# A change to a kernel

A Trainium2 kernel in raw Bass. Each change is traced through the code before it is run; then its result is given, and at the end why.

## The inputs

From the reference program:

~~~python
D_MODEL = 1024
BATCH = 1
SEQ = 512
DEPTH = 2
DEC_BATCH = 1
DEC_SEQ = 64
PAST_LEN = 512
CHUNK = 64
N_META = 16
Q_BLOCK = 128
N_EVEN = (DEPTH + 1) // 2
N_ODD = DEPTH // 2
HG_HEADS = 4
HG_DK = 128
HG_DV = 128
HG_QK = HG_HEADS * HG_DK
HG_VO = HG_HEADS * HG_DV
FOX_HEADS = 4
FOX_DH = 128
FOX_W = FOX_HEADS * FOX_DH
FOX_FORGET_INIT = 2.0
EVEN_IN = 2 * HG_QK + 2 * HG_VO + 3 * FOX_W + FOX_HEADS
EVEN_OUT = HG_VO + FOX_W
MLA_HEADS = 8
MLA_Q_LORA = 512
MLA_KV_LORA = 256
MLA_NOPE = 128
MLA_ROPE = 64
MLA_V = 128
ODD_IN = MLA_Q_LORA + MLA_KV_LORA + MLA_ROPE
ROPE_BASE = 10000.0
N_EXPERTS = 16
N_GROUPS = 4
EXPERTS_PER_GROUP = N_EXPERTS // N_GROUPS
TOP_K = 2
D_EXPERT = 256
ALPHA = (2 * DEPTH) ** 0.25
BETA = (8 * DEPTH) ** -0.25
LN_EPS = 1e-5
RMS_EPS = 1e-6
kernel_name = 'hybrid_streaming_encoder_step'
~~~

The reference program's inputs, by name, type and shape:

~~~text
x_prompt: float32 [1, 512, 1024]
x_sample: float32 [1, 64, 1024]
state_hgrn2: float32 [1, 1, 4, 128, 128]
cache_fox_k: float32 [1, 1, 512, 4, 128]
cache_fox_v: float32 [1, 1, 512, 4, 128]
cache_fox_logf: float32 [1, 1, 512, 4]
cache_mla_ckv: float32 [1, 1, 512, 256]
cache_mla_kpe: float32 [1, 1, 512, 64]
meta_tokens: float32 [16, 1024]
even_w_in: float32 [1, 1024, 3588]
hg_lb_logits: float32 [3, 512]
hg_norm_g: float32 [1, 4, 128]
fox_forget_bias: float32 [1, 4]
even_w_out: float32 [1, 1024, 1024]
mla_w_in: float32 [1, 1024, 832]
mla_q_norm_g: float32 [1, 512]
mla_kv_norm_g: float32 [1, 256]
mla_w_uq: float32 [1, 512, 1536]
mla_w_uk: float32 [1, 256, 8, 128]
mla_w_uv: float32 [1, 256, 8, 128]
mla_w_out: float32 [1, 1024, 1024]
ln_mix_g: float32 [2, 1024]
ln_mix_b: float32 [2, 1024]
ln_ffn_g: float32 [2, 1024]
ln_ffn_b: float32 [2, 1024]
router_w: float32 [1024, 16]
router_bias: float32 [16]
moe_w_gate: float32 [2, 16, 1024, 256]
moe_w_up: float32 [2, 16, 1024, 256]
moe_w_down: float32 [2, 16, 256, 1024]
~~~

## The kernel

This version passes the check below. Parts that the changes do not touch are left out, as marked.

~~~python
from contextlib import ExitStack
import numpy as np
import concourse.bass as bass
from concourse import mybir
F32 = mybir.dt.float32
BF16 = mybir.dt.bfloat16
I32 = mybir.dt.int32
ALU = mybir.AluOpType
ACT = mybir.ActivationFunctionType
AX = mybir.AxisListType.X
D = 1024
KD = D // 128
SEQ, NS, NM, PAST = 512, 64, 16, 512
TILES = [128, 128, 128, 128, NS + NM]
NT = len(TILES)
TOK = sum(TILES)
PAD = 128 * NT
META0 = SEQ + NS
HH, FH, MH = 4, 4, 8
DH = 128
QL, KVL, NOPE, ROPE = 512, 256, 128, 64
NE, DE = 16, 256
# ... lines 23 to 28 left out
NOV = 9
NSLOTS = (NE + NOV) * 128
# ... lines 31 to 85 left out
    def __init__(self, sem, keys, step=1):
        self.sem = sem
        self.at = {k: (n + 1) * step for n, k in enumerate(keys)}
        self.total = len(self.at) * step
# ... lines 90 to 93 left out
        self.eng, self.sem, self.n = eng, sem, 0
# ... lines 95 to 104 left out
def build_step(nc, const_where, consts, a, o):
# ... lines 106 to 108 left out
    y_all = nc.dram_tensor("y_rows", [NSLOTS, D], F32).ap()
    y_rows = [y_all, y_all]
    ctx = ExitStack()
    with ctx:
        def sb(name, shape, dt=F32):
            return ctx.enter_context(nc.sbuf_tensor(name, shape, dt))
        def sem(name):
            return ctx.enter_context(nc.semaphore(name))
        def signal(name, keys, step=1):
            return Signal(sem(name), keys, step)
        n_f32 = const_where["lev"][0]
        n_all = consts.shape[1]
        cst = sb("cst", [128, n_f32])
        cstb = sb("cstb", [128, n_all - n_f32], BF16)
        identb = sb("identb", [128, 128], BF16)
        iotab = sb("iotab", [128, 128], BF16)
        def const(name):
            lo, hi = const_where[name]
            return cst[:, lo:hi] if lo < n_f32 else cstb[:, lo - n_f32:hi - n_f32]
        ident, reset = const("ident"), const("reset")
# ... lines 129 to 132 left out
        xT = sb("xT", [128, KD, TOK])
        mixT = sb("mixT", [128, 4, TOK])
        ring = sb("ring", [128, 6 * SLOT])
        xr = sb("xr", [128, 2, D])
# ... lines 137 to 149 left out
        psum = [ctx.enter_context(nc.psum_tensor(f"pair{p}", [128, 1024], F32)) for p in range(4)]
# ... lines 151 to 153 left out
            def take(self, words):
                v = arena[:, self.n:self.n + words]
                self.n += words
                assert self.n <= ARENA, self.n
                return v
        r0 = Region()
        fq = r0.take(4 * TOK).rearrange("p (h t) -> p h t", h=4)
        fkT = r0.take(4 * TOK).rearrange("p (h t) -> p h t", h=4)
        hg_start = r0.n
        hv = r0.take(NT * 512).rearrange("p (i n) -> p i n", i=NT)
        hgate = r0.take(NT * 512).rearrange("p (i n) -> p i n", i=NT)
        qk = r0.take(2 * 2 * PAD).rearrange("p (b s t) -> p b s t", b=2, s=2)
        bn = r0.take(2 * 2 * PAD).rearrange("p (b s t) -> p b s t", b=2, s=2)
        x_in = arena[:, r0.n:r0.n + NT * D].rearrange("p (i n) -> p i n", i=NT)
# ... lines 168 to 179 left out
        consts_in = arena[:, 0:n_all - n_f32]
        r1 = Region(hg_start)
        fv = r1.take(NT * 512).rearrange("p (i n) -> p i n", i=NT)
        kpT = r1.take(4 * PAST).rearrange("p (h t) -> p h t", h=4)
        vp = r1.take(4 * 512).rearrange("p (j n) -> p j n", j=4)
        fks = r1.take(2 * 512).rearrange("p (b n) -> p b n", b=2)
        kps = r1.take(4 * 512).rearrange("p (b n) -> p b n", b=4)
# ... lines 187 to 193 stand in the diff
        probs = r1.take(2 * 592).rearrange("p (b t) -> p b t", b=2)
        diag = r1.take(2 * 128).rearrange("p (b t) -> p b t", b=2)
        pT = r1.take(2 * 640).rearrange("p (b t) -> p b t", b=2)
        r2 = Region()
        cqT = r2.take(4 * TOK).rearrange("p (k t) -> p k t", k=4)
# ... lines 199 to 228 left out
        lb, omlb, tl = col(4), col(4), col(12).rearrange("p (j c) -> p j c", j=3)
# ... lines 230 to 233 left out
        fb4 = col(1)
# ... lines 235 to 260 left out
        pair_of = {}
        alt = [0]
        def ticket(key, pair=None):
            if pair is None:
                pair = alt[0] % 2
# ... lines 266 to 290 stand in the diff
                ticket(("fk", i))
# ... lines 292 to 298 stand in the diff
            if i == 0:
                ticket(("nf", h, 0))
                ticket(("nf", h, 1))
            ticket(("S", n))
            ticket(("PT", n), 2 + n % 2)
# ... lines 304 to 337 left out
        class Pairs:
            def __init__(self, what):
                self.of = [signal(f"pair{p}_{what}", order[p]) for p in range(4)]
            def sem(self, key):
                return self.of[pair_of[key]].sem
            def __getitem__(self, key):
                return self.of[pair_of[key]][key]
        pe_full = Pairs("full")
        ps_free = Pairs("free")
        before = {}
# ... lines 348 to 350 left out
        def claim(pe, key):
            if key in before:
                pe.wait_ge(*ps_free[before[key]])
            return psum[pair_of[key]]
        def filled(eng, key):
            eng.wait_ge(*pe_full[key])
            return psum[pair_of[key]]
        class Written:
            def __init__(self, key_of):
# ... lines 360 to 373 stand in the diff
        v_sb = Written(lambda i: ("v", i))
        g_exp = signal("gate_exp_written", list(range(NT)))
        g_sb = signal("gate_written", list(range(NT)))
        q_sb = Written(lambda h: ("q", h))
        f_exp = signal("f_exp_written", list(range(HH)))
# ... lines 379 to 397 left out
        zero_st = signal("overflow_rows_zeroed", ["all"], 16 * NOV)
# ... lines 399 to 469 left out
        w_in_d = a["even_w_in"][0].rearrange("(k p) n -> p k n", p=128)
        mi_d = a["mla_w_in"][0].rearrange("(k p) n -> p k n", p=128)
        items = []
        def item(name, slot, nslots, src, last):
# ... lines 474 to 486 stand in the diff
        item("uk", 4, 1, a["mla_w_uk"][0].rearrange("(k p) h d -> p k (h d)", p=128), ("knp", 1, 3))
        item("uv", 5, 1, a["mla_w_uv"][0].rearrange("(k p) h d -> p k (h d)", p=128), ("mv", 1, 8))
        item("uq", 0, 3, a["mla_w_uq"][0].rearrange("(k p) n -> p k n", p=128), ("qn", 1, 3))
        item(("wo", 1, 0), 3, 2, wo_d[1][:, :, 0:512], ("wo", 1, 4))
        item(("wo", 1, 1), 0, 2, wo_d[1][:, :, 512:1024], ("wo", 1, 4))
        w_in = [signal(f"weights_loaded{s}", [it[0] for it in items if it[1] == s], 16) for s in range(6)]
        w_ff = sb("w_ff", [128, KD, 4])
        def weights(pe, name):
            it = next(x for x in items if x[0] == name)
            pe.wait_ge(*w_in[it[1]][name])
            return it[5]
# ... lines 498 to 528 left out
        def _(sp):
            def load_item(n):
                name, slot, _, src, _, view = items[n]
                for last in earlier_users(n):
                    sp.wait_ge(*pe_full[last])
                sp.dma_start(view, src).then_inc(w_in[slot].sem, 16)
            def load_expert(l, e):
                gu, dn = expert_place(e)
                s = we_in[e % 4].sem
# ... lines 538 to 543 stand in the diff
                last_att = 19 if l == 0 else N_ATT - 1
                sp.wait_ge(*oT_ps[last_att])
                if l == 0:
                    sp.wait_ge(*fv_st["all"])
                    for b in range(2):
                        sp.wait_ge(fk_st[b].sem, fk_st[b].total)
                    sp.wait_ge(*st_hg["all"])
                    sp.wait_ge(*lf_st["all"])
                else:
                    for b in range(2):
                        sp.wait_ge(mi_st[b].sem, mi_st[b].total)
                load_expert(l, 2)
                load_expert(l, 3)
                sp.wait_ge(*pe_full[("wo", l, 4)])
                load_expert(l, 0)
                load_expert(l, 1)
                for e in range(NE):
                    if e + 4 < NE:
                        sp.wait_ge(*dn_ps[(l, e)])
                        load_expert(l, e + 4)
                    sp.wait_ge(*y_sa[(l, e)])
                    sp.wait_ge(*y_sd[(l, e)])
                    sp.dma_start(y_rows[l][128 * e:128 * e + 128, :], yb[:, e % 2, :]).then_inc(y_st[e % 2].sem, 16)
# ... lines 567 to 570 left out
                sp.wait_ge(*ix_sb[l])
                count = sp.value_load(ovi[0:1, 0:1], min_val=0, max_val=NOV)
                with sp.Fori(0, NOV) as b:
                    with sp.If(count > b):
                        sp.wait_ge(*dn_ps[(l, 14)])
                        sp.wait_ge(mk["id"], b + 1)
                        sp.sem_inc(mk["turn"], 1)
# ... lines 578 to 586 left out
                        sp.wait_ge(mk["y"], b + 1)
                        sp.dma_start(y_rows[l][bass.ds(b * 128 + NE * 128, 128), :], yb[:, 0, :]
                                     ).then_inc(mk["st"], 16)
                        sp.wait_ge(mk["st"], b * 16 + 16)
                        sp.sem_inc(mk["turn"], 1)
# ... lines 592 to 594 left out
            for s in (st_hg, fv_st, lf_st, *fk_st, *mi_st, *x_st, *y_st):
                sp.wait_ge(s.sem, s.total)
        @block.gpsimd
        def _(pool):
            zrow = xr[:, 1, :]
            pool.memset(zrow, 0.0).then_inc(c_pool, 1)
# ... lines 601 to 608 stand in the diff
                    pool.wait_ge(*b_sb[h])
                if u >= 2:
                    pool.wait_ge(*pe_full[("A", u - 2)])
                for n, L in enumerate(LEVELS):
                    both, mid = pairs(bn[:, h % 2, 0, 128 * i:128 * i + 128], L)
# ... lines 614 to 619 stand in the diff
            pool.wait_ge(st_hg.sem, 32)
            pool.wait_ge(*og_sb[19])
            pool.wait_ge(*ogT_ps[19])
            pool.dma_start(vp, a["cache_fox_v"][0, 0].rearrange("(j p) h d -> p j (h d)", p=128)).then_inc(past_in.sem, 16)
            pool.dma_start(kps, a["cache_fox_k"][0, 0].rearrange("(j p) h d -> p j (h d)", p=128)).then_inc(past_in.sem, 16)
            pool.dma_start(lf[0:4, 0:PAST], a["cache_fox_logf"][0, 0].rearrange("t h -> h t"),
                           allow_slow_non_contiguous=True).then_inc(past_in.sem, 16)
            def store_rows(i, tile, prompt, sample, sm):
                for (lo, hi), dst in row_dst(i, prompt, sample):
                    pool.dma_start(dst, tile[lo:hi, :]).then_inc(sm, 16)
# ... lines 630 to 634 left out
            for i in range(NT):
                pool.wait_ge(*fv_sb[i])
                store_rows(i, fv[:, i, :], v2[0], v2[1], fv_st.sem)
            pool.wait_ge(*lf_sb["x"])
            fp = flf_prompt[0, 0].rearrange("t h -> h t")
            pool.dma_start(fp[:, NM:NM + SEQ], lf[0:4, PAST:PAST + SEQ], allow_slow_non_contiguous=True).then_inc(lf_st.sem, 16)
            pool.dma_start(fp[:, 0:NM], lf[0:4, PAST + META0:PAST + TOK], allow_slow_non_contiguous=True).then_inc(lf_st.sem, 16)
            pool.dma_start(flf_sample[0, 0].rearrange("t h -> h t"), lf[0:4, PAST + SEQ:PAST + META0],
                           allow_slow_non_contiguous=True).then_inc(lf_st.sem, 16)
            def load_residual(s, i):
# ... lines 645 to 649 left out
                if s == 0:
                    if i < 4:
                        pool.dma_start(xr[:, b, :], xf[0][128 * i:128 * i + 128, :]).then_inc(xr_in[b].sem, 16)
                    else:
                        pool.dma_start(xr[0:NS, b, :], xf[1][:, :]).then_inc(xr_in[b].sem, 16)
# ... lines 655 to 729 left out
            pool.dma_start(pst[:, :, 0:256], a["cache_mla_ckv"][0, 0].rearrange("(j p) n -> p j n", p=128)).then_inc(pastm_in.sem, 16)
            for c in range(2):
                pool.dma_start(pst[:, :, 256 + 64 * c:320 + 64 * c],
                               a["cache_mla_kpe"][0, 0].rearrange("(j p) n -> p j n", p=128)).then_inc(pastm_in.sem, 16)
# ... lines 734 to 741 left out
        def _(pe):
            def transpose_tile(s, i, src):
# ... lines 744 to 747 left out
                last.then_inc(pe_full.sem(("T", s, i)), 1)
            def to_tokens(key, i, w, n, chunks=KD, src=None, sl=None):
# ... lines 750 to 754 left out
                last.then_inc(pe_full.sem(key), 1)
            def to_features(key, w, src, ncol):
                ps = claim(pe, key)
                chunks = src.shape[1]
                for lo in range(0, ncol, 512):
                    hi = min(lo + 512, ncol)
                    for k in range(chunks):
# ... lines 762 to 774 stand in the diff
            def unit_a(u):
                h, i = units[u]
                P, c0 = TILES[i], 128 * i
                pe.wait_ge(*gm_sb[u])
                ps = claim(pe, ("A", u))
                n0 = 1 if i == 4 else 0
                for n in range(n0, NL):
                    pe.matmul(ps[0:P, 128 * n:128 * n + P], gbuf[:, u % 2, n, 0:P], gbuf[:, u % 2, n, 0:P],
                              start=True, stop=True)
                pe.matmul(ps[0:P, 896:896 + P], qk[:, h % 2, 0, c0:c0 + P], qk[:, h % 2, 1, c0:c0 + P],
                               start=True, stop=True).then_inc(pe_full.sem(("A", u)), 1)
            def unit_b(u):
                h, i = units[u]
                P, c0, hc = TILES[i], 128 * i, slice(128 * h, 128 * h + 128)
                pe.wait_ge(*qe_sb[h])
                if u > 0:
                    pe.wait_ge(*kdT_sb[u - 1])
                pe.transpose(kdT_bank[0:P, :], kd[:, h % 2, c0:c0 + P], ident).then_inc(kdT_ps.sem, 1)
                pe.wait_ge(*a_sb[u])
                if u > 0:
                    pe.wait_ge(*og_sb[u - 1])
                    pe.wait_ge(*s_sb[u - 1])
                oo = o_bank
                if i == 4:
                    pe.wait_ge(*state_in["all"])
                    pe.matmul(oo[NS:P, :], asb[0:P, u % 2, NS:P], hv[0:P, i, hc], start=True, stop=True)
                    pe.matmul(oo[0:NS, :], asb[0:P, u % 2, 0:NS], hv[0:P, i, hc], start=True, stop=False)
                    last = pe.matmul(oo[0:NS, :], qe[:, h % 2, SEQ:META0], ss_[:, h, :], start=False, stop=True)
                else:
                    pe.matmul(oo[0:P, :], asb[0:P, u % 2, 0:P], hv[0:P, i, hc], start=True, stop=False)
                    last = pe.matmul(oo[0:P, :], qe[:, h % 2, c0:c0 + P], sp_[:, h, :], start=False, stop=True)
                last.then_inc(o_ps.sem, 1)
                pe.wait_ge(*kdT_sb[u])
                if i == 4:
                    pe.matmul(s_bank[:, 0:128], kdT[NS:NS + NM, u % 2, :], hv[NS:NS + NM, 4, hc], start=True, stop=True)
                    last = pe.matmul(s_bank[:, 128:256], kdT[0:NS, u % 2, :], hv[0:NS, 4, hc], start=True, stop=True)
                else:
                    last = pe.matmul(s_bank[:, 0:128], kdT[0:P, u % 2, :], hv[0:P, i, hc], start=True, stop=True)
                last.then_inc(s_ps.sem, 1)
            def unit_c(u):
                P = TILES[units[u][1]]
                pe.wait_ge(*og_sb[u])
                if u > 0:
                    pe.wait_ge(*ogT_sb[u - 1])
# ... lines 819 to 847 stand in the diff
                if i < NT:
                    fk_step(i)
                j = i - 1
                P = TILES[j]
                pe.wait_ge(*fk_sb[j])
                ps = claim(pe, ("fkt", j))
                for h in range(4):
                    last = pe.transpose(ps[:, 128 * h:128 * h + P], fks[0:P, j % 2, 128 * h:128 * h + 128], ident[0:P, 0:P])
                last.then_inc(pe_full.sem(("fkt", j)), 1)
# ... lines 857 to 864 stand in the diff
                for h in range(4):
                    last = pe.transpose(ps[:, 128 * h:128 * h + 128], kps[:, j, 128 * h:128 * h + 128], ident)
                last.then_inc(pe_full.sem(("kp", j)), 1)
            def att_scores(n):
                kind, h, i = att_units[n]
# ... lines 870 to 890 left out
                last.then_inc(pe_full.sem(("S", n)), 1)
# ... lines 892 to 903 left out
            def att_values(n):
                kind, h, i = att_units[n]
# ... lines 906 to 919 left out
            def attention(first, last):
                for n in range(first, last + 2):
                    if n < last:
                        kind, h, i = att_units[n]
                        if kind == "fox" and i == 0:
                            for s in range(2):
                                ps = claim(pe, ("nf", h, s))
                                lo = 512 - 512 * s
# ... lines 928 to 958 left out
                    last.then_inc(pe_full.sem(("wo", l, i)), 1)
# ... lines 960 to 1122 left out
            for i in range(NT):
# ... lines 1124 to 1130 left out
                last.then_inc(pe_full.sem(("qp", i)), 1)
# ... lines 1132 to 1136 left out
            for g in range(2):
# ... lines 1138 to 1142 left out
                for j in range(9):
# ... lines 1144 to 1149 left out
                    last.then_inc(pe_full.sem(("mv", g, j)), 1)
# ... lines 1151 to 1153 left out
                pe.wait_ge(*kn_sb[(g, 3)])
                pe.wait_ge(*knp_sb[(g, 3)])
                attention(20 + 20 * g, 40 + 20 * g)
            out_and_experts(1)
        @block.scalar
# ... lines 1159 to 1173 stand in the diff
            act.dma_start(rbias, a["router_bias"].partition_broadcast(128)).then_inc(vec_in.sem, 16)
            act.dma_start(w_ff[:, :, :], w_in_d[:, :, 3584:3588]).then_inc(vec_in.sem, 16)
            def evac_tile(s, i):
                P, key = TILES[i], ("T", s, i)
                ps = filled(act, key)
                copy(xT[:, :, 128 * i:128 * i + P], ps[:, :].rearrange("p (k t) -> p k t", k=KD)[:, :, 0:P]).then_inc(ps_free.sem(key), 1)
            for i in range(0, NT, 2):
# ... lines 1181 to 1208 stand in the diff
                if h >= 2:
                    act.wait_ge(*s_sb[5 * (h - 2) + 4])
                act.activation(qe[:, b, :], bn[:, b, 1, :], ACT.Exp)
                for i, (lo, hi) in enumerate([(128 * i, 128 * i + 128) for i in range(4)]
                                             + [(SEQ, META0), (META0, TOK)]):
                    last = bn[:, b, 1, hi - 1:hi]
                    act.activation(ebl[:, b, i:i + 1], last, ACT.Exp)
                    e = act.activation(kd[:, b, lo:hi], bn[:, b, 0, lo:hi], ACT.Exp, bias=last)
                e.then_inc(eb_sb.sem, 1)
            def decays(u):
                act.wait_ge(*d_sb[u])
                act.activation(gbuf[:, u % 2, :, :], gbuf[:, u % 2, :, :], ACT.Exp).then_inc(de_sb.sem, 1)
            def unit_b(u):
                h, i = units[u]
                P, b = TILES[i], u % 2
                act.wait_ge(*kdT_ps[u])
                if u >= 2:
                    act.wait_ge(*s_ps[u - 2])
                copy(kdT[0:P, b, :], kdT_bank[0:P, :]).then_inc(kdT_sb.sem, 1)
                act.wait_ge(*o_ps[u])
                if u >= 2:
                    act.wait_ge(*og_sb[u - 2])
                st = hstat[0:P, 2 * b:2 * b + 1]
                chain(act.activation(junk[0:P, 0:128], o_bank[0:P, :], ACT.Square, accum_out=st))
                chain(act.activation(st, st, ACT.Ln, scale=1.0 / DH, bias=eps_rms[0:P]))
                act.activation(hstat[0:P, 2 * b + 1:2 * b + 2], st, ACT.Exp, scale=-0.5).then_inc(o_rs.sem, 1)
            def unit_c(u):
                h, i = units[u]
                P = TILES[i]
                act.wait_ge(*ogT_ps[u])
                copy(mixT[:, h, 128 * i:128 * i + P], ogT_bank[:, 0:P]).then_inc(ogT_sb.sem, 1)
            def copy_scaled(dst, key, n, scale):
                act.mul(dst, filled(act, key)[:, 0:n], scale).then_inc(ps_free.sem(key), 1)
            def fk_copy(i):
                P, key = TILES[i], ("fk", i)
                if i == 0:
                    act.wait_ge(*st_hg["all"])
                    act.wait_ge(*og_sb[19])
                    act.wait_ge(*ogT_ps[19])
                if i >= 2:
# ... lines 1249 to 1277 stand in the diff
                    fk_copy(i)
                j, P = i - 1, TILES[i - 1]
                key = ("fkt", j)
                copy(fkT[:, :, 128 * j:128 * j + P],
                          filled(act, key)[:, 0:512].rearrange("p (h t) -> p h t", h=4)[:, :, 0:P]).then_inc(ps_free.sem(key), 1)
            for i in range(NT):
                P, key = TILES[i], ("fv", i)
                copy(fv[0:P, i, :], filled(act, key)[0:P, 0:512]).then_inc(ps_free.sem(key), 1)
            act.wait_ge(*lf_x["x"])
            chain(act.activation(l2[0:4, :], l2[0:4, :], ACT.Exp, scale=-1.0))
            act.activation(l2[0:4, :], l2[0:4, :], ACT.Ln, bias=one[0:4]).then_inc(lf_l.sem, 1)
            for j in range(4):
                key = ("kp", j)
                copy(kpT[:, :, 128 * j:128 * j + 128], filled(act, key)[:, 0:512].rearrange("p (h t) -> p h t", h=4)).then_inc(ps_free.sem(key), 1)
            def att_exp(n):
                kind, _, i = att_units[n]
# ... lines 1294 to 1302 left out
                else:
                    if n >= 2:
                        act.wait_ge(*pe_full[("PT", n - 2)])
# ... lines 1306 to 1328 left out
            def out_and_experts(l):
# ... lines 1330 to 1342 left out
                for e in range(NE + 1):
                    if e < NE:
# ... lines 1345 to 1347 left out
                        lo = 512 * (e % 2)
# ... lines 1349 to 1393 left out
            for j in range(NT):
                P, key = TILES[j], ("qt", j)
                act.mul(qpT[:, :, 128 * j:128 * j + P],
                             filled(act, key)[:, 0:512].rearrange("p (k t) -> p k t", k=4)[:, :, 0:P], SC_MLA).then_inc(ps_free.sem(key), 1)
            for g in range(2):
# ... lines 1399 to 1405 left out
                if g == 0:
                    for b in range(2):
                        act.wait_ge(mi_st[b].sem, mi_st[b].total)
                    act.wait_ge(*pe_full[("qt", 4)])
                for j in range(9):
                    P, key = (TILES[j] if j < 5 else 128), ("mv", g, j)
                    copy(mv_[0:P, j, :], filled(act, key)[0:P, 0:512]).then_inc(ps_free.sem(key), 1)
# ... lines 1413 to 1415 left out
        def _(dve):
            chain = Chain(dve, c_dve)
            tt, ts, stt, copy = dve.tensor_tensor, dve.tensor_scalar, dve.scalar_tensor_tensor, dve.tensor_copy
            def bc(v, n):
                return v.unsqueeze(len(v.shape)).to_broadcast(list(v.shape) + [n])
            dve.memset(eps_rms, RMS_EPS)
            dve.memset(eps_ln, LN_EPS)
            dve.memset(one, 1.0)
# ... lines 1424 to 1440 stand in the diff
            chain(dve.tensor_reduce(se4, tl.rearrange("p j c -> p c j"), AX, ALU.add))
# ... lines 1442 to 1448 stand in the diff
                chain(dve.reciprocal(hgate[0:P, i, :], hgate[0:P, i, :]))
                tt(hgate[0:P, i, :], hgate[0:P, i, :], hgn[0:P, :], ALU.mult).then_inc(g_sb.sem, 1)
            def f_steps(h):
                b = h % 2
                f0, f1, f2 = (ft[:, n, 0:TOK] for n in range(3))
                dve.wait_ge(*ps_free[("f", h)])
                chain(ts(f1, f0, 1e37, 1.0, ALU.min, ALU.add))
                chain(dve.reciprocal(f1, f1))
                chain(ts(f2, f0, 1e37, omlb[:, h:h + 1], ALU.min, ALU.mult))
                if h >= 2:
                    last = ("A", 5 * (h - 2) + 4)
# ... lines 1460 to 1467 stand in the diff
                tt(kd[:, b, 0:TOK], kd[:, b, 0:TOK], qk[:, b, 0, 0:TOK], ALU.mult).then_inc(qe_sb.sem, 1)
            def levels(u):
                h, i = units[u]
                dve.wait_ge(*de_sb[u])
                for n, L in enumerate(LEVELS):
                    both, _ = pairs(qk[:, h % 2, 0, 128 * i:128 * i + 128], L)
                    g = gbuf[:, u % 2, n, :].rearrange("p (q s r) -> p q s r", s=2, r=L)
                    last = tt(g, g, both, ALU.mult)
                last.then_inc(gm_sb.sem, 1)
            def unit_a(u):
                _, i = units[u]
                P, n0 = TILES[i], (1 if i == 4 else 0)
                key = ("A", u)
                ps = filled(dve, key)[0:P, 128 * n0:1024].rearrange("p (l t) -> p l t", t=128)[:, :, 0:P]
                m = am[0:P, 128 * n0:1024].rearrange("p (l t) -> p l t", t=128)[:, :, 0:P]
                if u >= 1:
                    dve.wait_ge(*a_sb[u - 1])
                tt(m, ps, lev[0:P, n0:8, 0:P], ALU.mult).then_inc(ps_free.sem(key), 1)
                dve.wait_ge(*ps_free[key])
                if u >= 2:
                    dve.wait_ge(*o_ps[u - 2])
                dve.tensor_reduce(asb[0:P, u % 2, 0:P], m.rearrange("p l t -> p t l"), AX, ALU.add).then_inc(a_sb.sem, 1)
            def unit_b(u):
                h, i = units[u]
                P, b = TILES[i], u % 2
                dve.wait_ge(*s_ps[u])
                if i == 4:
                    dve.wait_ge(*state_in["all"])
                    copy(sp_[:, h, :], s_bank[:, 0:128])
                    last = stt(ss_[:, h, :], ss_[:, h, :], ebl[:, h % 2, 4:5], s_bank[:, 128:256], ALU.mult, ALU.add)
                else:
                    last = stt(sp_[:, h, :], sp_[:, h, :], ebl[:, h % 2, i:i + 1], s_bank[:, 0:128], ALU.mult, ALU.add)
                last.then_inc(s_sb.sem, 1)
                dve.wait_ge(*o_rs[u])
                if u >= 2:
                    dve.wait_ge(*ogT_ps[u - 2])
# ... lines 1504 to 1531 stand in the diff
            chain(stt(lf[0:4, PAST:PAST + TOK], l1[0:4, :], 0.0, l2[0:4, :], ALU.min, ALU.subtract))
            own, ones = PAST, const("ones")
            scan_of = lambda lo, hi, init: dve.tensor_tensor_scan(
                ff[0:4, lo:hi], ones[0:4, 0:1].to_broadcast([4, hi - lo]), lf[0:4, lo:hi], init, ALU.mult, ALU.subtract)
            scan_of(0, PAST, 0.0)
# ... lines 1537 to 1539 left out
            def att_max(n):
                kind, h, i = att_units[n]
# ... lines 1542 to 1557 left out
                if kind == "fox":
                    if n >= 2:
                        dve.wait_ge(*pe_full[("PT", n - 2)])
# ... lines 1561 to 1563 left out
                    ts(nmax[0:P, b:b + 1], amax[0:P, b:b + 1], -1.0, None, ALU.mult).then_inc(mx_sb.sem, 1)
# ... lines 1565 to 1583 left out
            def att_out(n):
                kind, h, i = att_units[n]
# ... lines 1586 to 1710 left out
            def experts(l):
# ... lines 1712 to 1716 left out
                def hidden(e):
                    b, lo = e % 2, 512 * (e % 2)
# ... lines 1719 to 1856 left out
def kernel(**inputs):
# ... lines 1858 to 1862 left out
    consts = nc.dram_tensor("shape_constants", blob.shape, F32, kind="ExternalInput").ap()
# ... lines 1864 to 1871 left out
~~~

## The check

Each version is built for the chip and then run in the instruction-level simulator with its race detector on. The run must end, and the outputs must be finite and agree with the reference within bounds. A version can fail by a data race, a semaphore race, a deadlock, NaN or inf, wrong values, a read of memory that it has not written, or a refusal by the build. The simulator fills memory that was never written with NaN and refuses most reads of bytes that still belong to an earlier tile.

## Change 1, to the kernel above

~~~diff
--- before.py
+++ after.py
@@ -187,7 +187,7 @@
         nfb = r1.take(2 * 592).rearrange("p (s t) -> p s t", s=2)
         lf = r1.take(PAST + TOK)
         ff = r1.take(PAST + TOK)
-        l1, l2 = r1.take(TOK), r1.take(TOK)
+        l1, l2 = xr[:, 1, 0:TOK], r1.take(TOK)
         sel4 = r1.take(4 * 128).rearrange("p (h t) -> p h t", h=4)
         ATT = 2 * 592 + 2 * 128 + 2 * 640
         r1.n = max(r1.n, ARENA - ATT)
@@ -266,25 +266,31 @@
                 alt[0] += 1
             order[pair].append(key)
             pair_of[key] = pair
-        HG_ORDER = [("q", 0), ("f", 0), ("q", 1), ("f", 1), ("U", 0), ("q", 2), ("flush", 0), ("f", 2),
-                    ("U", 1), ("q", 3), ("flush", 1), ("f", 3), ("U", 2), ("fq", 0), ("flush", 2),
-                    ("fq", 1), ("fq", 2), ("fq", 3), ("U", 3), ("fk", 0), ("flush", 3)]
+        lo_k, hi_k, all_k = range(0, KD // 2), range(KD // 2, KD), range(KD)
+        BETWEEN = {15: ("fq", 2, hi_k), 16: ("fq", 3, lo_k), 17: ("fq", 3, hi_k), 18: ("lf", 0, all_k)}
+        for h in range(HH - 1):
+            BETWEEN[5 * h] = ("f", h + 1, lo_k)
+            BETWEEN[5 * h + 1] = ("f", h + 1, hi_k)
+            BETWEEN[5 * h + 2] = ("q", h + 1, lo_k)
+            BETWEEN[5 * h + 3] = ("q", h + 1, hi_k)
+            BETWEEN[5 * h + 4] = ("fq", h, all_k if h < 2 else lo_k)
         units = [(h, i) for h in range(HH) for i in UNIT_TILES]
         fox_units = [("fox", h, i) for h in range(FH) for i in range(NT)]
         mla_units = [("mla", h, i) for h in range(MH) for i in range(NT)]
         att_units = fox_units + mla_units
         for i in range(NT):
             ticket(("T", -1, i))
+        ticket(("f", 0))
         for i in range(NT):
             ticket(("v", i))
+        ticket(("q", 0))
         for i in range(NT):
             ticket(("g", i))
-        for kind, n in HG_ORDER:
-            if kind == "U":
-                for u in range(5 * n, 5 * n + 5):
-                    ticket(("A", u), 2)
-            elif kind != "flush":
-                ticket((kind, n), 0)
+        for u in range(len(units)):
+            if u in BETWEEN and KD - 1 in BETWEEN[u][2]:
+                ticket(BETWEEN[u][:2], 0)
+            ticket(("A", u), 2)
+        ticket(("fk", 0), 0)
         alt[0] = 1
         for i in range(1, NT + 1):
             if i < NT:
@@ -292,7 +298,6 @@
             ticket(("fkt", i - 1))
         for i in range(NT):
             ticket(("fv", i))
-        ticket(("lf",))
         for j in range(4):
             ticket(("kp", j))
         for n, (_, h, i) in enumerate(fox_units):
@@ -360,14 +365,16 @@
                 self.key_of = key_of
             def __getitem__(self, k):
                 return ps_free[self.key_of(k)]
+        id_in = signal("identity_loaded", ["all"], 16)
         cst_in = signal("constants_loaded", ["all"], 32)
         cst_b = signal("constants_ready", ["dve"])
-        vec_in = signal("vectors_loaded", ["all"], 16 * 6)
+        lbl_in = signal("lower_bound_logits_loaded", ["all"], 16)
+        vec_in = signal("vectors_loaded", ["all"], 16 * 5)
         state_in = signal("states_loaded", ["all"], 16)
-        past_in = signal("past_fox_loaded", ["all"], 16 * 9)
-        pastm_in = signal("past_mla_loaded", ["all"], 16 * 12)
+        past_in = signal("past_fox_loaded", ["all"], 48)
+        pastm_in = signal("past_mla_loaded", ["all"], 48)
         mg_in = signal("mla_gains_loaded", ["all"], 32)
-        x_loaded = signal("x_loaded", ["all"], 16 * 6)
+        x_loaded = [signal(f"x_loaded{i}", ["all"], 32 if i == 4 else 16) for i in range(NT)]
         evac = Written(lambda k: k)
         lb_done = signal("lower_bound_logits_ready", ["max"])
         lb_e = signal("lower_bound_exps_ready", ["exp"])
@@ -474,13 +481,13 @@
             k, n = src.shape[1], src.shape[2]
             view = ring[:, slot * SLOT:slot * SLOT + k * n].rearrange("p (k n) -> p k n", k=k)
             items.append((name, slot, nslots, src, last, view))
-        for name, c, slot, last in (("v", 2, 0, ("v", 4)), ("g", 3, 2, ("g", 4)), ("q", 0, 4, ("q", 3)),
-                                    ("f", 1, 0, ("f", 3)), ("fq", 4, 2, ("fq", 3)), ("fk", 5, 4, ("fk", 4)),
-                                    ("fv", 6, 0, ("fv", 4))):
+        for name, c, slot, last in (("f", 1, 0, ("f", 3)), ("v", 2, 2, ("v", 4)), ("q", 0, 4, ("q", 3)),
+                                    ("g", 3, 2, ("g", 4)), ("fq", 4, 2, ("fq", 3)), ("fk", 5, 0, ("fk", 4)),
+                                    ("fv", 6, 4, ("fv", 4))):
             item(name, slot, 2, w_in_d[:, :, 512 * c:512 * c + 512], last)
         wo_d = [a[n][0].rearrange("(k p) n -> p k n", p=128) for n in ("even_w_out", "mla_w_out")]
         item(("wo", 0, 0), 2, 2, wo_d[0][:, :, 0:512], ("wo", 0, 4))
-        item(("wo", 0, 1), 4, 2, wo_d[0][:, :, 512:1024], ("wo", 0, 4))
+        item(("wo", 0, 1), 0, 2, wo_d[0][:, :, 512:1024], ("wo", 0, 4))
         n_items0 = len(items)
         item("mi0", 0, 2, mi_d[:, :, 0:512], ("mi", 4))
         item("mi1", 2, 2, mi_d[:, :, 512:832], ("mi", 4))
@@ -538,6 +545,10 @@
                 sp.dma_start(gu[:, :, 0:DE], gate_d[l * NE + e]).then_inc(s, 16)
                 sp.dma_start(gu[:, :, DE:2 * DE], up_d[l * NE + e]).then_inc(s, 16)
                 sp.dma_start(dn, down_d[l * NE + e]).then_inc(s, 16)
+            for i in (0, 2):
+                sp.dma_start(x_in[:, i, :], a["x_prompt"][0, 128 * i:128 * i + 128, :]).then_inc(x_loaded[i].sem, 16)
+            sp.dma_start(x_in[0:NS, 4, :], a["x_sample"][0]).then_inc(x_loaded[4].sem, 16)
+            sp.dma_start(x_in[NS:NS + NM, 4, :], a["meta_tokens"]).then_inc(x_loaded[4].sem, 16)
             for n in range(n_items0):
                 load_item(n)
             for l in range(2):
@@ -601,8 +612,6 @@
             pool.wait_ge(c_pool, 1)
             xf = [a["x_prompt"][0], a["x_sample"][0], a["meta_tokens"]]
             st_hg_dst = [hg_prompt[0, 0].rearrange("h k v -> k h v"), hg_sample[0, 0].rearrange("h k v -> k h v")]
-            for n in range(NOV):
-                pool.dma_start(y_all[128 * (NE + n):128 * (NE + n) + 128, :], zrow).then_inc(zero_st.sem, 16)
             for u, (h, i) in enumerate(units):
                 if i == 4:
                     pool.wait_ge(*nb_sb[h])
@@ -614,6 +623,9 @@
                     dst = gbuf[:, u % 2, n, :].rearrange("p (q s r) -> p q s r", s=2, r=L)
                     last = pool.tensor_tensor(dst, both, mid, ALU.subtract)
                 last.then_inc(d_sb.sem, 1)
+                if u == 4:
+                    for n in range(NOV):
+                        pool.dma_start(y_all[128 * (NE + n):128 * (NE + n) + 128, :], zrow).then_inc(zero_st.sem, 16)
             pool.wait_ge(*s_sb[19])
             pool.dma_start(st_hg_dst[0], sp_).then_inc(st_hg.sem, 16)
             pool.dma_start(st_hg_dst[1], ss_).then_inc(st_hg.sem, 16)
@@ -762,13 +774,14 @@
                         last = pe.matmul(ps[0:w.shape[2], lo:hi], w[:, k, :], src[:, k, lo:hi],
                                          start=(k == 0), stop=(k == chunks - 1))
                 last.then_inc(pe_full.sem(key), 1)
-            pe.wait_ge(*cst_in["all"])
-            pe.wait_ge(x_loaded.sem, 16 * 6)
+            pe.wait_ge(*id_in["all"])
             for i in range(NT):
+                pe.wait_ge(*x_loaded[i]["all"])
                 transpose_tile(-1, i, x_in[:, i, :])
             pe.wait_ge(*evac[("T", -1, 4)])
             pe.wait_ge(*evac[("T", -1, 3)])
-            for nm in ("v", "g"):
+            for head0, nm in (("f", "v"), ("q", "g")):
+                to_features((head0, 0), weights(pe, head0)[:, :, 0:128], xT, TOK)
                 w = weights(pe, nm)
                 for i in range(NT):
                     to_tokens((nm, i), i, w, 512)
@@ -819,29 +832,33 @@
                 pe.transpose(ogT_bank[:, 0:P], og[0:P, u % 2, :], ident[0:P, 0:P]).then_inc(ogT_ps.sem, 1)
             def fk_step(i):
                 to_tokens(("fk", i), i, weights(pe, "fk"), 512)
-            for kind, n in HG_ORDER:
-                if kind in ("q", "f", "fq"):
-                    w = weights(pe, kind)
-                    to_features((kind, n), w[:, :, 128 * n:128 * n + 128], xT, TOK)
-                elif kind == "fk":
-                    fk_step(n)
-                elif kind == "U":
-                    if n == 0:
-                        pe.wait_ge(*v_sb[4])
-                        pe.wait_ge(*ps_free[("g", 4)])
-                        pe.wait_ge(*ps_free[("g", 3)])
-                    for m in range(5):
-                        u = 5 * n + m
-                        unit_a(u)
-                        if m >= 1:
-                            unit_b(u - 1)
-                        if m >= 2:
-                            unit_c(u - 2)
-                else:
-                    u = 5 * n + 4
-                    unit_b(u)
-                    unit_c(u - 1)
-                    unit_c(u)
+            def project(kind, n, ks):
+                key = (kind, n)
+                w = w_ff if kind == "lf" else weights(pe, kind)[:, :, 128 * n:128 * n + 128]
+                ps = claim(pe, key) if 0 in ks else psum[pair_of[key]]
+                for k in ks:
+                    for lo, hi in ((0, 512), (512, TOK)):
+                        last = pe.matmul(ps[0:w.shape[2], lo:hi], w[:, k, :], xT[:, k, lo:hi],
+                                         start=(k == 0), stop=(k == KD - 1))
+                if KD - 1 in ks:
+                    last.then_inc(pe_full.sem(key), 1)
+            pe.wait_ge(*v_sb[4])
+            pe.wait_ge(*ps_free[("g", 4)])
+            pe.wait_ge(*ps_free[("g", 3)])
+            for u in range(len(units)):
+                if u == 18:
+                    pe.wait_ge(vec_in.sem, vec_in.total)
+                if u in BETWEEN:
+                    project(*BETWEEN[u])
+                unit_a(u)
+                if u >= 1:
+                    unit_b(u - 1)
+                if u >= 2:
+                    unit_c(u - 2)
+            fk_step(0)
+            unit_b(19)
+            unit_c(18)
+            unit_c(19)
             pe.wait_ge(*kdT_sb[19])
             pe.wait_ge(*og_sb[19])
             for i in range(1, NT + 1):
@@ -857,8 +874,6 @@
             w = weights(pe, "fv")
             for i in range(NT):
                 to_tokens(("fv", i), i, w, 512)
-            pe.wait_ge(vec_in.sem, vec_in.total)
-            to_features(("lf",), w_ff, xT, TOK)
             pe.wait_ge(past_in.sem, 48)
             for j in range(4):
                 ps = claim(pe, ("kp", j))
@@ -1159,15 +1174,14 @@
         def _(act):
             chain = Chain(act, c_act)
             copy = act.copy
-            act.dma_start(cst[:, :], consts[:, 0:n_f32]).then_inc(cst_in.sem, 16)
+            act.dma_start(cst[:, 0:128], consts[:, 0:128]).then_inc(id_in.sem, 16)
+            for i in (1, 3):
+                act.dma_start(x_in[:, i, :], a["x_prompt"][0, 128 * i:128 * i + 128, :]).then_inc(x_loaded[i].sem, 16)
+            act.dma_start(tl, a["hg_lb_logits"].rearrange("j (c p) -> p j c", p=128),
+                          allow_slow_non_contiguous=True).then_inc(lbl_in.sem, 16)
+            act.dma_start(cst[:, 128:n_f32], consts[:, 128:n_f32]).then_inc(cst_in.sem, 16)
             act.dma_start(consts_in, consts[:, n_f32:n_all]).then_inc(cst_in.sem, 16)
-            for i in range(4):
-                act.dma_start(x_in[:, i, :], a["x_prompt"][0, 128 * i:128 * i + 128, :]).then_inc(x_loaded.sem, 16)
-            act.dma_start(x_in[0:NS, 4, :], a["x_sample"][0]).then_inc(x_loaded.sem, 16)
-            act.dma_start(x_in[NS:NS + NM, 4, :], a["meta_tokens"]).then_inc(x_loaded.sem, 16)
             act.dma_start(hgn, a["hg_norm_g"][0].rearrange("h v -> (h v)").partition_broadcast(128)).then_inc(vec_in.sem, 16)
-            act.dma_start(tl, a["hg_lb_logits"].rearrange("j (c p) -> p j c", p=128),
-                          allow_slow_non_contiguous=True).then_inc(vec_in.sem, 16)
             act.dma_start(fb4[0:4, :], a["fox_forget_bias"].rearrange("o h -> h o"),
                           allow_slow_non_contiguous=True).then_inc(vec_in.sem, 16)
             act.dma_start(rw[:, :, :], a["router_w"].rearrange("(k p) n -> p k n", p=128)).then_inc(vec_in.sem, 16)
@@ -1181,28 +1195,22 @@
                 evac_tile(-1, i)
             act.wait_ge(*pe_full[("T", -1, 3)])
             act.dma_start(ss_, a["state_hgrn2"][0, 0].rearrange("h k v -> k h v")).then_inc(state_in.sem, 16)
-            for i in range(NT):
-                P = TILES[i]
-                copy(hv[0:P, i, :], filled(act, ("v", i))[0:P, 0:512]).then_inc(ps_free.sem(("v", i)), 1)
-            for i in range(NT):
-                P = TILES[i]
-                key = ("g", i)
-                act.activation(hgate[0:P, i, :], filled(act, key)[0:P, 0:512], ACT.Exp, scale=-1.0).then_inc(ps_free.sem(key), 1)
-                if i == 0:
-                    act.wait_ge(*lb_done["max"])
-                    act.activation(tl, tl, ACT.Exp).then_inc(lb_e.sem, 1)
+            act.wait_ge(*lb_done["max"])
+            act.activation(tl, tl, ACT.Exp).then_inc(lb_e.sem, 1)
             def q_copy(h):
                 if h >= 2:
                     last = ("A", 5 * (h - 2) + 4)
                     act.wait_ge(*pe_full[last])
                 copy(qk[:, h % 2, 1, 0:TOK], filled(act, ("q", h))[:, 0:TOK]).then_inc(ps_free.sem(("q", h)), 1)
-            def f_steps(h):
-                b = h % 2
+            def f_exp(h):
                 if h >= 1:
                     act.wait_ge(*b_sb[h - 1])
                 act.activation(ft[:, 0, 0:TOK], filled(act, ("f", h))[:, 0:TOK], ACT.Exp, scale=-1.0).then_inc(ps_free.sem(("f", h)), 1)
+            def f_log(h):
                 act.wait_ge(*f_sig[h])
                 act.activation(ft[:, 2, 0:TOK], ft[:, 0, 0:TOK], ACT.Ln).then_inc(f_ln.sem, 1)
+            def b_steps(h):
+                b = h % 2
                 act.wait_ge(*b_sb[h])
                 act.mul(bn[:, b, 0, :], bn[:, b, 1, :], -1.0).then_inc(nb_sb.sem, 1)
                 act.wait_ge(*nb_sb[h])
@@ -1249,29 +1257,40 @@
                     act.wait_ge(*pe_full[("fkt", i - 2)])
                     act.wait_ge(fk_st[i % 2].sem, 16 * (i // 2))
                 copy(fks[0:P, i % 2, :], filled(act, key)[0:P, 0:512]).then_inc(ps_free.sem(key), 1)
-            for kind, n in HG_ORDER:
-                if kind == "q":
-                    q_copy(n)
-                elif kind == "f":
-                    f_steps(n)
-                elif kind == "fq":
+            f_exp(0)
+            for i in range(NT):
+                P = TILES[i]
+                copy(hv[0:P, i, :], filled(act, ("v", i))[0:P, 0:512]).then_inc(ps_free.sem(("v", i)), 1)
+                if i == 1:
+                    f_log(0)
+            q_copy(0)
+            b_steps(0)
+            decays(0)
+            for i in range(NT):
+                P, key = TILES[i], ("g", i)
+                act.activation(hgate[0:P, i, :], filled(act, key)[0:P, 0:512], ACT.Exp, scale=-1.0).then_inc(ps_free.sem(key), 1)
+            for u in range(20):
+                h, m = u // 5, u % 5
+                if u + 1 < 20:
+                    decays(u + 1)
+                if u in BETWEEN and BETWEEN[u][0] == "fq" and KD - 1 in BETWEEN[u][2]:
+                    n = BETWEEN[u][1]
                     copy_scaled(fq[:, n, :], ("fq", n), TOK, SC_FOX)
-                elif kind == "U":
-                    if n == 0:
-                        decays(0)
-                    for m in range(5):
-                        u = 5 * n + m
-                        if u + 1 < 20:
-                            decays(u + 1)
-                        if m >= 1:
-                            unit_b(u - 1)
-                        if m >= 2:
-                            unit_c(u - 2)
-                elif kind == "flush":
-                    u = 5 * n + 4
-                    unit_b(u)
-                    unit_c(u - 1)
-                    unit_c(u)
+                if u >= 1:
+                    unit_b(u - 1)
+                if u >= 2:
+                    unit_c(u - 2)
+                if h + 1 < HH:
+                    if m == 1:
+                        f_exp(h + 1)
+                    elif m == 2:
+                        f_log(h + 1)
+                    elif m == 3:
+                        q_copy(h + 1)
+                        b_steps(h + 1)
+            unit_b(19)
+            unit_c(18)
+            unit_c(19)
             fk_copy(0)
             for i in range(1, NT + 1):
                 if i < NT:
@@ -1424,17 +1443,13 @@
             dve.memset(lg, 0.0)
             dve.memset(ft[:, 2, TOK:PAD], 0.0)
             chain(dve.memset(qk[:, :, :, TOK:PAD], 0.0))
-            dve.wait_ge(*cst_in["all"])
-            copy(cstb[:, :], consts_in)
-            copy(identb[:, :], ident)
-            copy(iotab[:, :], const("iota")).then_inc(cst_b.sem, 1)
             def evac_tile(s, i):
                 P, key = TILES[i], ("T", s, i)
                 ps = filled(dve, key)
                 copy(xT[:, :, 128 * i:128 * i + P], ps[:, :].rearrange("p (k t) -> p k t", k=KD)[:, :, 0:P]).then_inc(ps_free.sem(key), 1)
             for i in range(1, NT, 2):
                 evac_tile(-1, i)
-            dve.wait_ge(vec_in.sem, vec_in.total)
+            dve.wait_ge(*lbl_in["all"])
             chain(dve.tensor_reduce(mx4, tl.rearrange("p j c -> p c j"), AX, ALU.max))
             tt(tl, tl, mx4.unsqueeze(1).to_broadcast([128, 3, 4]), ALU.subtract).then_inc(lb_done.sem, 1)
             dve.wait_ge(*lb_e["exp"])
@@ -1442,7 +1457,7 @@
             chain(dve.reciprocal(se4, se4))
             chain(tt(lb, tl[:, 0, :], se4, ALU.mult))
             chain(ts(omlb, lb, -1.0, 1.0, ALU.mult, ALU.add))
-            for i in range(NT):
+            def gate(i):
                 P, key = TILES[i], ("g", i)
                 dve.wait_ge(*ps_free[key])
                 chain(ts(hgate[0:P, i, :], hgate[0:P, i, :], 1.0, None, ALU.add))
@@ -1460,8 +1475,12 @@
                     dve.wait_ge(*pe_full[last])
                 chain(tt(qk[:, b, 0, 0:TOK], f2, f1, ALU.mult))
                 ts(f0, f1, omlb[:, h:h + 1], lb[:, h:h + 1], ALU.mult, ALU.add).then_inc(f_sig.sem, 1)
+            def b_scan(h):
+                b = h % 2
                 dve.wait_ge(*f_ln[h])
                 dve.tensor_tensor_scan(bn[:, b, 1, :], reset, ft[:, 2, :], 0.0, ALU.mult, ALU.add).then_inc(b_sb.sem, 1)
+            def decayed(h):
+                b = h % 2
                 dve.wait_ge(*eb_sb[h])
                 dve.wait_ge(*q_sb[h])
                 tt(qe[:, b, 0:TOK], qe[:, b, 0:TOK], qk[:, b, 1, 0:TOK], ALU.mult)
@@ -1504,28 +1523,40 @@
                 dve.wait_ge(*g_sb[i])
                 stt(og[0:P, b, :], o_bank[0:P, :], hstat[0:P, 2 * b + 1:2 * b + 2],
                                hgate[0:P, i, 128 * h:128 * h + 128], ALU.mult, ALU.mult).then_inc(og_sb.sem, 1)
-            for kind, n in HG_ORDER:
-                if kind == "f":
-                    f_steps(n)
-                elif kind == "U":
-                    if n == 0:
-                        levels(0)
-                    for m in range(5):
-                        u = 5 * n + m
-                        if u + 1 < 20:
-                            levels(u + 1)
-                        unit_a(u)
-                        if m >= 1:
-                            unit_b(u - 1)
-                elif kind == "flush":
-                    unit_b(5 * n + 4)
+            f_steps(0)
+            dve.wait_ge(*cst_in["all"])
+            copy(cstb[:, :], consts_in)
+            copy(identb[:, :], ident)
+            copy(iotab[:, :], const("iota")).then_inc(cst_b.sem, 1)
+            b_scan(0)
+            decayed(0)
+            levels(0)
+            dve.wait_ge(vec_in.sem, vec_in.total)
+            for i in range(NT):
+                gate(i)
+            for u in range(20):
+                h, m = u // 5, u % 5
+                if h + 1 < HH:
+                    if m == 2:
+                        f_steps(h + 1)
+                    elif m == 3:
+                        b_scan(h + 1)
+                    elif m == 4:
+                        decayed(h + 1)
+                if u + 1 < 20:
+                    levels(u + 1)
+                unit_a(u)
+                if u >= 1:
+                    unit_b(u - 1)
+            unit_b(19)
+            dve.wait_ge(*zero_st["all"])
+            ps = filled(dve, ("lf", 0))
+            ts(l1[0:4, :], ps[0:4, 0:TOK], fb4[0:4, :], None, ALU.add).then_inc(ps_free.sem(("lf", 0)), 1)
             dve.wait_ge(*st_hg["all"])
             dve.wait_ge(*ogT_ps[19])
             for h in range(4):
                 copy(sel4[0:4, h, :], ident[0:4, h:h + 1].to_broadcast([4, 128]))
-            ps = filled(dve, ("lf",))
-            ts(l1[0:4, :], ps[0:4, 0:TOK], fb4[0:4, :], None, ALU.add).then_inc(ps_free.sem(("lf",)), 1)
-            dve.wait_ge(*ps_free[("lf",)])
+            dve.wait_ge(*ps_free[("lf", 0)])
             stt(l2[0:4, :], l1[0:4, :], -1.0, l1[0:4, :], ALU.mult, ALU.max).then_inc(lf_x.sem, 1)
             dve.wait_ge(*lf_l["x"])
             dve.wait_ge(past_in.sem, 48)
~~~

### Trace

1. Hunks in order.
 - `l1` moves from the arena to `xr[:, 1, 0:TOK]`.
 - `HG_ORDER` becomes `BETWEEN`; tickets are re-ordered, `("lf", 0)` is ticketed on pair 0 inside the unit loop, and `("fk", 0)` follows on pair 0.
 - Signals: `id_in` 16, `lbl_in` 16, `vec_in` 80, `past_in` and `pastm_in` 48, five `x_loaded`.
 - Weight ring: f at slot 0, v 2, q 4, g 2, fq 2, fk 0, fv 4, second wo half at 0.
 - SP loads x tiles 0, 2, 4; ACT loads 1, 3. The pool moves the zero stores to u == 4.
 - PE: f0 and q0 are projected before v and g; half projections run between units; `lf` at u = 18; `fk_step(0)` before `unit_b(19)`.
 - ACT and DVE: f, q and decay steps are spread over the units; DVE evacuates `lf` after `unit_b(19)`.

2. Does `l1` meet the zero row? `zrow = xr[:, 1, :]` is the source of nine stores, each adding 16 to `zero_st`, whose total is 16 * 9 = 144. DVE has `dve.wait_ge(*zero_st["all"])` before its `ts(l1[0:4, :], ...)`, so the stores have read the row. The last reader shown, `chain(stt(lf[0:4, PAST:PAST + TOK], l1...`, comes before the pool's residual loads through `pool.wait_ge(*lf_sb["x"])`, if the unseen increment of `lf_sb` stands after that `stt`, as its stored data requires.

3. Semaphore totals. `vec_in` keeps hgn, fb4, rw, rbias and w_ff: 5 * 16 = 80, the new total. `tl` goes to `lbl_in`. `cst_in` gets two DMAs, 32. `x_loaded[4]` gets two, 32, and the others one each. `past_in` gets vp, kps and lf, 48. `pst` has one plus two, 48. All agree.

4. Constants. PE waits `id_in` before using `ident`; DVE reads `ident` for `identb` after `evac_tile`, which waits on PE transposes that waited for `id_in`. `reset` is read in `b_scan(0)`, after `dve.wait_ge(*cst_in["all"])`. `consts_in` is at arena word 0, over fq; the first fq write is ACT's at u = 4, behind PE work that needs DVE's later `a_sb`. Whether `consts_in` reaches hv at word 2 * 2368 = 4736 depends on the left-out constant table.

5. Ring. SP loads f (0-1), v (2-3), q (4-5), then g after `("v", 4)`, fq after `("g", 4)`, fk after `("f", 3)`, and fv after `("q", 3)`. PE uses f, v, q, g in that order, and f3 and q3 end at u = 11 and 13, without needing fk or fv. The loads do not block each other in a circle.

6. Pair numbers at the front. T0 to T4 take pairs 0,1,0,1,0; f0 takes 1; v0 to v4 take 0,1,0,1,0; q0 takes 1; g0 to g4 take 0,1,0,1,0. PE's order f0, v, q0, g equals the ticket order. v1 on pair 1 needs f0 freed by ACT's `f_exp(0)`, which precedes its v copies. g1 needs q0 freed by `q_copy(0)`, which precedes the g evacuations. `f_log(0)` after v1 needs `f_sig[0]`; DVE reaches `f_steps(0)` without needing later ACT work. This closes.

7. First head boundary, h = 0.
 - PE projects f1 in u = 0 and 1, q1 in u = 2 and 3, and fq0 at u = 4.
 - ACT runs `f_exp(1)` at the end of u = 1; DVE runs `f_steps(1)` at the start of u = 2; ACT runs `f_log(1)` at the end of u = 2; DVE runs `b_scan(1)` at the start of u = 3; ACT runs `q_copy(1)` and `b_steps(1)` at the end of u = 3; DVE runs `decayed(1)` at the start of u = 4.
 - ACT's `unit_b(u - 1)` at u = 2 needs PE's `unit_b(1)`, which needs `a_sb[1]` and `og_sb[0]`, both from DVE iteration 1. No circle arises.
 - The pool's unit 5 needs `nb_sb[1]`, given in ACT iteration 3, before ACT asks for `decays(5)` in iteration 4.

8. A split accumulation: `project` claims only when 0 is in `ks`, starts with `start=(k == 0)` and signals when `KD - 1` is in `ks`. The column ranges 0:512 and 512:592 are separate banks of a 1024-word pair, so one start does not clear the other's bits; the Trainium skill's PSUM page says such a clear covers one 2 KiB bank. The interleaved A matmuls go to pair 2.

9. Middle heads: `q_copy(2)` waits `pe_full[("A", 4)]`, and `b_steps(2)`'s qe write waits `s_sb[4]`; the buffers of head 0 are finished by u = 8. These waits are kept.

10. Last trips, pair 0. The ticket order is ..., `("fq", 2)` at u = 15, `("fq", 3)` at u = 17, `("lf", 0)` at u = 18 (`all_k` contains 7), then `ticket(("fk", 0), 0)`. So fk0's predecessor on pair 0 is lf0. `claim` does `pe.wait_ge(*ps_free[before[key]])`. The lines that fill `before` and the body of `to_tokens` are left out; the name, and the need to protect the pair, indicate predecessor on the pair and a claim.

11. Who frees lf0? Only DVE: `ts(l1[0:4, :], ps[0:4, 0:TOK], ...).then_inc(ps_free.sem(("lf", 0)), 1)`. In DVE's program this follows the loop up to u = 19 (which ends with `unit_b(18)`), then `unit_b(19)`, then the `zero_st` wait. DVE's `unit_b(19)` begins with `dve.wait_ge(*s_ps[19])`.

12. Who raises `s_ps` for unit 19? PE's `unit_b(19)`, by `last.then_inc(s_ps.sem, 1)`. In PE's loop, u = 19 runs only `unit_b(18)`. After it stand `fk_step(0)`, `unit_b(19)`, `unit_c(18)`, `unit_c(19)`. PE's instruction order puts fk0's claim in front of `unit_b(19)`.

13. Could something else release lf0? ACT's unit loop matches only `BETWEEN[u][0] == "fq"`, and no other printed line increments that key. Could the old layout have had the circle? There fk0 followed fq3 on pair 0, freed by ACT's `copy_scaled` before its flush, while `lf` came after fv. The circle is therefore new: PE at fk0 waits for DVE's lf evacuation, DVE waits for `s_ps[19]`, and that needs PE past fk0. ACT's `unit_b(19)` waits for `kdT_ps[19]` and stops too.

14. Anything earlier? PE's `vec_in` wait at u = 18 completes, because those DMAs wait for nothing. The `zero_st` stores are issued at pool u = 4, so they finish as well. The printed order shows no earlier stop.

15. The circle of steps 10 to 13 holds on every schedule, since each engine issues in program order, and it is reached when unit 19 is due to be flushed. The unseen constant table of step 4 is only a possible race. The forecast is a hang at `fk_step(0)`; the remaining doubt is the left-out claim in `to_tokens`.

Verdict before the run: it deadlocks (chance of passing: 4 in 100).

### Result

The version deadlocked.

~~~text
DeadlockException: Deadlock detected!
simulate(): machine quiescent with 38 timeline(s) still parked — deadlock:
  Core 0: PE waits for ACT, ACT waits for PE.
  The program has branches, so an instruction said to be still to come may never run.
  Core 0: PE is stuck at I-1967 (Matmult, kernel.py:765): pair0_free (Sem104) is 19 and must be >= 20. ACT I-6024 (TensorCopy, kernel.py:1259) would add 1, but comes 12 instruction
~~~

## Trying a fix

Steps 10 to 13 found it: PE's `fk_step(0)` needs `pair0_free` 20, with `lf` the twentieth key; 19 stops at `fq3`. ACT I-6024 is `fk_copy(0)`, only the next adder; the message is cut there. DVE must free `lf` before `unit_b(19)`, keeping the early `fk_step(0)`.

~~~diff
--- before.py
+++ after.py
@@ -1549,8 +1549,8 @@
                 if u >= 1:
                     unit_b(u - 1)
-            unit_b(19)
             dve.wait_ge(*zero_st["all"])
             ps = filled(dve, ("lf", 0))
             ts(l1[0:4, :], ps[0:4, 0:TOK], fb4[0:4, :], None, ALU.add).then_inc(ps_free.sem(("lf", 0)), 1)
+            unit_b(19)
             dve.wait_ge(*st_hg["all"])
             dve.wait_ge(*ogT_ps[19])
~~~

DVE's `unit_b(18)` and the `lf` matmuls need only PE work in front of `fk_step(0)`, and the zero stores leave the pool at unit 4. The twentieth free therefore arrives, PE reaches `unit_b(19)`, and DVE follows. No count or space total changes, and `l1` lies outside the arena. The remaining risk is a race or a wait in the later phases, where the moved `l2` and the new weight slots have not yet been exercised. Chance of passing: 86 in 100.

The patched version passed the check.

The run confirms that the early release ends the deadlock; the patched version was not run on a chip. The patch cures the fault: `fk_step(0)` keeps its place, and DVE's `unit_b(19)` now follows the evacuation. Putting PE's `fk_step(0)` after its `unit_b(19)` would also serve, but gives that place up. "only the next adder" is false: DVE's `lf` release is next. `unit_b(18)` also needs ACT's `o_rs[18]`, against "need only PE work".

## Why change 1 failed

The deciding rule is that each engine meets its waits in program order. It comes from the code: a release that one engine makes late cannot serve a claim that another engine issues early, if the late engine first needs work placed behind that claim.

The old kernel was protected because fk0 followed fq3 on its pair, and `copy_scaled` frees that key before ACT's flush. A chip, not run, would likely hang too.

The trace in hindsight. The forecast of a hang at `fk_step(0)` was right, and steps 10 to 13 decided it. Step 10 rested on the left-out body of `to_tokens` and on how `before` is filled; the message bears out both, since the stuck instruction is a Matmult that waits for the count of the key in front of fk0. Step 4's doubt about `consts_in` reaching hv at word 4736 rests on a left-out table; the patched version, which passes, does not touch those lines.

To carry over. When a new user is inserted before an existing one in a shared PSUM pair's ticket order, check that the engine freeing the new user reaches that release without needing work the claiming engine issues after its next claim on that pair.
